# A change to a kernel

A Trainium2 kernel in Tile. Each change is traced through the code before it is run; then its result is given, and at the end why.

## The inputs

From the reference program:

~~~python
D_MODEL = 1024
BATCH = 1
SEQ = 128
DEPTH = 2
DEC_BATCH = 1
DEC_SEQ = 512
PAST_LEN = 128
GRID_W = 64
ROPE_THETA = 10000.0
Q_BLOCK = 128
EPS = 1e-6
MLA_HEADS = 8
MLA_NOPE = 64
MLA_ROPE = 32
MLA_V = 64
MLA_Q_LORA = 384
MLA_KV_LORA = 256
MLA_WIDTH = MLA_HEADS * MLA_V
MLA_SCALE = (MLA_NOPE + MLA_ROPE) ** -0.5
SWA_HEADS = 8
SWA_KV_HEADS = 2
SWA_DH = 64
SWA_WIDTH = SWA_HEADS * SWA_DH
WINDOW = 128
SWA_SCALE = SWA_DH ** -0.5
GDN_HEADS = 4
GDN_DK = 128
GDN_DV = 128
GDN_WIDTH = GDN_HEADS * GDN_DV
CONV_K = 3
GDN_CHUNK = 64
ATT_HEADS = 4
ATT_KV_HEADS = 2
ATT_DH = 128
ATT_WIDTH = ATT_HEADS * ATT_DH
ATT_SCALE = ATT_DH ** -0.5
L0_SPLIT = (MLA_Q_LORA, MLA_KV_LORA, MLA_ROPE, MLA_WIDTH, SWA_WIDTH, SWA_KV_HEADS * SWA_DH, SWA_KV_HEADS * SWA_DH, SWA_WIDTH)
L1_SPLIT = (GDN_HEADS * (2 * GDN_DK + GDN_DV), 2 * GDN_HEADS, 2 * GDN_HEADS, GDN_WIDTH, ATT_WIDTH, ATT_KV_HEADS * ATT_DH, ATT_KV_HEADS * ATT_DH, ATT_WIDTH)
L0_COLS = sum(L0_SPLIT)
NEG = -1e30
~~~

The reference program's inputs, by name, type and shape:

~~~text
x_prompt: float32 [1, 128, 1024]
x_sample: float32 [1, 512, 1024]
cache_l0_mla_ckv: float32 [1, 128, 256]
cache_l0_mla_krope: float32 [1, 128, 32]
cache_l0_swa_k: float32 [1, 128, 2, 64]
cache_l0_swa_v: float32 [1, 128, 2, 64]
state_l1_gdn: float32 [1, 2, 4, 128, 128]
cache_l1_attn_k: float32 [1, 128, 2, 128]
cache_l1_attn_v: float32 [1, 128, 2, 128]
c: float32 [1, 1024]
c_ctx: float32 [1024]
w_mod0: float32 [1024, 3072]
b_mod0: float32 [3072]
ln0: float32 [1024]
w_in0: float32 [1024, 2464]
mla_q_norm: float32 [384]
w_uq: float32 [384, 768]
mla_kv_norm: float32 [256]
w_ukv: float32 [256, 1024]
swa_sink: float32 [8]
w_out0: float32 [1024, 1024]
w_mod1: float32 [1024, 3072]
b_mod1: float32 [3072]
ln1: float32 [1024]
w_in1: float32 [1024, 3600]
gdn_conv: float32 [3, 1536]
gdn_a_log: float32 [2, 4]
gdn_dt_bias: float32 [2, 4]
gdn_norm: float32 [128]
att_q_norm: float32 [128]
att_k_norm: float32 [128]
w_out1: float32 [1024, 1024]
ln_f: float32 [1024]
~~~

## The kernel

This version passes the check below. Parts that the changes do not touch are left out, as marked.

~~~python
import math
from contextlib import ExitStack
import numpy as np
import concourse.bass as bass
import concourse.tile as tile
from concourse import mybir
from concourse._compat import with_exitstack
from concourse.masks import make_identity
F32 = mybir.dt.float32
F32R = mybir.dt.float32r
AF = mybir.ActivationFunctionType
ALU = mybir.AluOpType
# ... lines 13 to 17 left out
NTOK = 640
NT = 5
EPS = 1e-6
NEG = -1e30
MLA_SCALE = 96 ** -0.5
SWA_SCALE = 64 ** -0.5
ATT_SCALE = 128 ** -0.5
# ... lines 25 to 32 left out
class Kern:
    def __init__(self, ctx, tc, io):
        self.ctx, self.tc, self.nc, self.io = ctx, tc, tc.nc, io
        self.n = 0
        self.dve_share = 2
    def pool(self, name, bufs=1, space=None, ctx=None, side=None):
        kw = {} if space is None else {"space": space}
        if space is not DRAM:
            kw["reuse_waits"] = "tile"
        if side is not None:
            kw["side"] = side
        return (ctx or self.ctx).enter_context(self.tc.tile_pool(name=name, bufs=bufs, **kw))
    def t(self, pool, shape, tag, dt=F32, bufs=None):
        self.n += 1
        kw = {} if bufs is None else {"bufs": bufs}
        return pool.tile(list(shape), dt, tag=tag, name=f"{tag}_{self.n}", **kw)
    def setup(self):
# ... lines 50 to 52 left out
        self.dram = self.pool("dram", space=DRAM)
# ... lines 54 to 58 left out
    def banks(self, ctx, **roles):
        self.n += 1
        self.ps = self.pool(f"ps_{self.n}", space=PSUM, ctx=ctx)
        self.roles = roles
        for r in roles:
            self.acc2() if r == "S2" else self.acc1(r)
    def acc2(self):
        return self.t(self.ps, [128, 2, 512], "S2", bufs=self.roles["S2"])
    def acc1(self, role="tr"):
        if role not in self.roles:
            self.nb = getattr(self, "nb", 0) + 1
            role = ("sc", "tr", "sc", "tr", "sc", "o")[self.nb % 6]
        return self.t(self.ps, [128, 512], role, bufs=self.roles[role])
    def ranked(self, rank):
        def deco(f):
            def g(*a):
                with self.tc.high_priority(rank):
                    return f(*a)
            return g
        return deco
    def blk(self, role="tr"):
        return self.acc1(role).rearrange("p (a b) -> p a b", b=128)
    def load(self, out, src, eng=None):
        return (eng or self.nc.sync).dma_start(out=out, in_=src)
# ... lines 83 to 89 stand in the diff
        nc.tensor.matmul(out, ah, bh, start=start, stop=False)
        nc.tensor.matmul(out, ah, bl, start=False, stop=False)
        nc.tensor.matmul(out, al, bh, start=False, stop=stop)
    def transpose(self, out, in_):
        p = in_.shape[0]
        self.nc.tensor.transpose(out, in_, self.ident[:p, :p])
    def rstd(self, out, ssq, n):
        nc = self.nc
        w = out.shape[1]
        nc.gpsimd.tensor_scalar(out=out, in0=ssq, scalar1=1.0 / n, scalar2=EPS, op0=ALU.mult, op1=ALU.add)
        nc.gpsimd.tensor_tensor(out=out, in0=out, in1=self.nhalf[:, :w], op=ALU.pow)
    def sumsq(self, out, src, junk):
        self.nc.scalar.activation(out=junk, in_=src, func=AF.Square, accum_out=out)
    def unit(self, src, shape, whl=None):
        raw = self.t(self.wraw, [128] + shape, "wraw")
        self.load(raw, src)
        if isinstance(whl, tuple):
            hi, lo = whl
        else:
            hi = self.t(whl or self.whl, [128] + shape, "whi", F32R)
            lo = self.t(whl or self.whl, [128] + shape, "wlo", F32R)
        self.nu = getattr(self, "nu", 0) + 1
        self.split(raw, hi, lo, self.nc.gpsimd if self.nu % 3 == 0 else self.nc.vector)
        return hi, lo
    def unit_in(self, src, raw, hi, lo, eng):
        a, b = src.shape[1:]
        raw, hi, lo = (v[:, 0:a * b].rearrange("p (a b) -> p a b", b=b) for v in (raw, hi, lo))
        self.load(raw, src)
        self.split(raw, hi, lo, eng)
        return hi, lo
    def proj_tok(self, name, n, hT, use, order="k", us=None, pre=None):
        hh, hl = hT
# ... lines 122 to 153 left out
    def proj_col(self, src, hT, use):
        hh, hl = hT
        us = [self.unit(src[i], [4, 128]) for i in range(2)]
        ps = [self.acc1("pj")[:, 0:320] for _ in range(2)]
        for i in range(2):
            wh, wl = us[i]
            for f in range(2):
                r = slice(f * 320, f * 320 + 320)
                for k in range(4):
                    kk = 4 * i + k
                    self.mm3(ps[f], (wh[:, k, :], wl[:, k, :]), (hh[:, kk, r], hl[:, kk, r]), kk == 0, kk == KD - 1)
        use(ps)
# ... lines 166 to 169 left out
        self.sc = self.t(self.const, [128, 8, 32], "sc")
# ... lines 171 to 213 left out
    def mod_gate(self, m, c, role="tr"):
        mp = self.acc1(role)
        bias = self.t(m["pool"], [128, 256], "bmg", bufs=1)
        self.load(bias, self.io[f"bmg{m['l']}"][c])
        self.gemv_mm(m, self.io[f"w_mod{m['l']}"][4 + c], mp)
        ms = self.t(m["pool"], [128, 256], "ms", bufs=2)
        self.nc.vector.tensor_tensor(out=ms, in0=mp[:, 0:256], in1=bias, op=ALU.add)
        for k in range(2):
            for f in range(2):
                r = 32 * (2 * k + f)
                self.load(m["gate"][k, :, 512 * c + 256 * f:512 * c + 256 * f + 256], ms[r:r + 2, :])
# ... lines 225 to 232 left out
    def xhat(self, x, junk):
# ... lines 234 to 236 left out
        rs = self.t(self.small, [128, 1], "rs")
# ... lines 238 to 253 left out
    def softmax(self, S, shape, pool, scale, l, tag="P"):
# ... lines 255 to 260 left out
        src = S
# ... lines 262 to 265 left out
    def factors(self, L, rd, pool, tag="rB", bufs=1):
# ... lines 267 to 275 left out
        nh = n // NT
# ... lines 277 to 288 left out
    def layer0(self, m0, m1):
        nc, io = self.nc, self.io
        cact, cin, csw = ExitStack(), ExitStack(), ExitStack()
        cps = ExitStack()
        self.banks(cps, pj=5, tr=3)
# ... lines 294 to 330 left out
        hT = [Blocks(half(i + "0"), half(i + "1")) for i in "hl"]
# ... lines 332 to 335 left out
        def use_ta(t, ps):
# ... lines 337 to 344 left out
            rs = self.t(self.small, [128, 1], "rs")
# ... lines 346 to 398 left out
        def use_qk(j):
            def use(ps):
                X = self.t(tmp, [128, NTOK], "tX", bufs=3)
                for f in range(2):
                    self.evac(X[:, f * 320:f * 320 + 320], ps[f])
                if j == 4:
                    pt = self.acc1()
                    self.transpose(pt[:, 0:128], X[:, 0:128])
                    ko = self.t(tmp, [128, 128], "kbo")
                    for h in range(2):
                        nc.vector.tensor_copy(ko[:, 64 * h:64 * h + 64].rearrange("p (a x i) -> p x a i", a=2, x=2),
                                              pt[:, 64 * h:64 * h + 64].rearrange("p (x a i) -> p x a i", a=2, x=2))
                    self.load(io["swa_k"], ko)
                Xs = self.t(tmp, [128, NTOK], "Xs")
                for q in range(4):
                    self.load(Xs[32 * q:32 * q + 32, :], X[32 * (q ^ 1):32 * (q ^ 1) + 32, :])
                nc.vector.tensor_tensor(out=X, in0=X, in1=rb[:, 0, :], op=ALU.mult)
                nc.gpsimd.tensor_tensor(out=Xs, in0=Xs, in1=rb[:, 1, :], op=ALU.mult)
                nc.vector.tensor_tensor(out=X, in0=X, in1=Xs, op=ALU.add)
                if j < 4:
                    for g in range(2):
                        r, ro = slice(64 * g, 64 * g + 64), slice(64 - 64 * g, 128 - 64 * g)
                        self.split(X[r], qB[g][r, j, :], qB[g][ro, j, :], nc.gpsimd if g >= 1 else nc.vector)
                else:
                    Xv = X.rearrange("p (a b) -> p a b", b=128)
                    for g in range(2):
                        r = slice(64 * g, 64 * g + 64)
                        self.split(Xv[r, 0:1], kB[g][0][r, 0:1, :], kB[g][1][r, 0:1, :])
                        self.split(Xv[r, 1:5], kB[g][0][r, 2:6, :], kB[g][1][r, 2:6, :])
                        for i in range(2):
                            self.load(kB[g][i][64 - 64 * g:128 - 64 * g], kB[g][i][r], nc.gpsimd)
# ... lines 430 to 433 left out
        def use_tb(t, ps):
# ... lines 435 to 438 left out
            rs = self.t(self.small, [128, 1], "rs")
# ... lines 440 to 476 left out
        def use_z(z, j):
            def use(ps):
                for f in range(2):
                    nc.scalar.activation(out=z[:, j, f * 320:f * 320 + 320], in_=ps[f], func=AF.Silu)
# ... lines 481 to 511 left out
        cps = ExitStack()
        self.banks(cps, S2=2, pj=1, tr=2, o=1)
        self.dve_share = 2
        ptp = self.pool("swaPT", bufs=2, ctx=csw, side="right")
        KS = {0: (1, 4), 1: (1, 5), 2: (3, 7), 3: (4, 7)}
# ... lines 517 to 523 left out
        def swa_scores(j, u):
# ... lines 525 to 527 left out
            for q in ((0, 1) if u == 0 else (2, 3, 4)):
                S = self.acc2()
                if q == 4:
                    k0, k1, qs = 0, 1, slice(0, 128)
                else:
                    k0, k1 = KS[q]
# ... lines 534 to 557 left out
        def swa_values(j, u, Ps):
            o = self.acc1("o")
            q0 = 2 * u
# ... lines 561 to 589 left out
        def z_raw(j):
            def use(ps):
                for f in range(2):
                    self.evac(zA[:, j, f * 320:f * 320 + 320], ps[f])
# ... lines 594 to 596 left out
        def mla_setup():
            flat = lambda v: v.rearrange("p a b -> p (a b)")
# ... lines 599 to 613 left out
        def col3(w, cols, x, nk, half, use, wide=False):
# ... lines 615 to 620 left out
        def heads_q(j):
            Qj = Q[j % 2]
            def use_q(r, ps):
                for e in range(2):
                    p = slice(64 * e, 64 * e + 64)
                    self.split(ps[p], Qj[e][p, 0, r], Qj[e][p, 1, r])
            col3(uq[j // 2], slice((j % 2) * 128, (j % 2) * 128 + 128), cqT, 3, 320, use_q, j == 0)
            for e in range(2):
                r0 = 64 if e == 0 else 32
# ... lines 630 to 637 left out
        uq, uk, uv, Q, K = [], [], [], [], []
# ... lines 639 to 654 left out
        with cm:
# ... lines 656 to 659 left out
            V = self.t(vp, [128, 6, 512], "V")
            @self.ranked(50)
            def scores(j, u):
# ... lines 663 to 665 left out
                for q in (2 * u, 2 * u + 1):
                    qs = slice(128 + 128 * q, 256 + 128 * q)
                    for e in range(2):
                        Qe, Ke = Q[j % 2][e][0:96 + 32 * e], K[j % 2][e][0:96 + 32 * e]
                        S = self.acc2()
# ... lines 671 to 675 left out
                if u == 1:
                    for e in range(2):
                        Qe, Ke = Q[j % 2][e][0:96 + 32 * e], K[j % 2][e][0:96 + 32 * e]
                        S = self.acc2()[:, 0, :]
# ... lines 680 to 682 left out
            def values(j, u, Ps):
                o = self.acc1("o")
                hc = [slice((2 * j + e) * 64, (2 * j + e) * 64 + 64) for e in range(2)]
                rr = [slice(64 * e, 64 * e + 64) for e in range(2)]
# ... lines 687 to 744 left out
    def out_proj(self, l, yT, m, use_x, xsrc, pool, order=range(NT), mid=None):
# ... lines 746 to 748 left out
        for c in range(2):
# ... lines 750 to 753 left out
            for t in order:
# ... lines 755 to 760 left out
                ps = self.acc1("pj")
                for n, k in enumerate((4, 5, 6, 7, 0, 1, 2, 3)):
# ... lines 763 to 769 left out
    def layer1(self, m1, hT, chT, cps, wraw, whl, us_a):
        nc, io = self.nc, self.io
        c1 = ExitStack()
        self.dve_share = 2
        act = self.pool("l1act", ctx=c1)
        qD = [self.t(act, [128, 4, NTOK], f"qD{i}", F32R) for i in "hl"]
        kD = [self.t(act, [128, 2, 768], f"kD{i}", F32R) for i in "hl"]
        vD = [self.t(act, [128, 6, 256], f"vD{i}", F32R) for i in "hl"]
        KQ = self.t(act, [128, 2, 4, NTOK], "KQ")
        Vn = self.t(act, [128, NT, 512], "Vn")
        gab = self.t(act, [128, NT, 16], "gab")
        gc = self.t(act, [128, 2, NT, 4], "gc")
        sc = {k: self.t(act, [128, 2, NT, 4], f"s_{k}") for k in ("beta", "egc", "negc", "egl", "kdec")}
        rq = self.t(act, [128, NT, 4], "rq")
        zc_d = self.t(self.dram, [NT, 128, 512], "zc_d")
        zd_d = self.t(self.dram, [4, 128, NTOK], "zd_d")
# ... lines 786 to 792 stand in the diff
        self.wraw = wraw
        self.whl = whl
        wm = self.pool("wmod1", bufs=2, ctx=right, side="right")
        self.wmod = lambda: self.t(wm, [128, 512], "wmod")
        tmp = self.pool("l1tmp", bufs=2, ctx=right, side="right")
        t26 = lambda n=NTOK + 3: self.t(tmp, [128, NTOK + 3], "t26", bufs=6)[:, :n]
# ... lines 799 to 801 left out
        gqa = self.t(rp, [128, 128], "gqa")
        self.load(gk, io["att_k_norm"].partition_broadcast(128))
        self.load(gqa, io["att_q_norm"].partition_broadcast(128))
        rD = self.t(rp, [128, 2, 4, 64], "ropeD")
        self.load(rD, io["c_ropeD"])
        vc = t26(256)
        self.load(vc, io["cache_attn_v"])
        self.split(vc, vD[0][:, 5, :], vD[1][:, 5, :])
        ck = self.t(rp, [128, 2, 128], "ckd")
        self.load(ck, io["cache_attn_kT"])
        self.split(ck, kD[0][:, :, 640:768], kD[1][:, :, 640:768])
        def norm_rope(t, ps, nh, g):
            n = nh * 128
            q = t26(n)
            qv = q.rearrange("p (h d) -> p h d", d=128)
            pv = ps[:, :n].rearrange("p (h d) -> p h d", d=128)
            ss = self.t(self.small, [128, 4], "ssq4")[:, :nh]
            for h in range(nh):
                self.sumsq(ss[:, h:h + 1], pv[:, h, :], qv[:, h, :])
            self.rstd(ss, ss, 128)
            nc.vector.tensor_tensor(out=qv, in0=pv, in1=ss.unsqueeze(2).to_broadcast([128, nh, 128]), op=ALU.mult)
            nc.gpsimd.tensor_tensor(out=qv, in0=qv, in1=g.unsqueeze(1).to_broadcast([128, nh, 128]), op=ALU.mult)
            if t == 0:
                return q
            r, w = t26(n), t26(n)
            q5, r5, w5 = (v.rearrange("p (h a x i) -> p h a x i", a=2, x=2, i=32) for v in (q, r, w))
            for a in range(2):
                c = rD[:, 0, t - 1, 32 * a:32 * a + 32].unsqueeze(1).unsqueeze(1).to_broadcast([128, nh, 2, 32])
                s = rD[:, 1, t - 1, 32 * a:32 * a + 32].unsqueeze(1).to_broadcast([128, nh, 32])
                nc.vector.tensor_tensor(out=r5[:, :, a], in0=q5[:, :, a], in1=c, op=ALU.mult)
                for x in range(2):
                    nc.gpsimd.tensor_tensor(out=w5[:, :, a, x], in0=q5[:, :, a, 1 - x], in1=s, op=ALU.mult)
                nc.vector.tensor_tensor(out=r5[:, :, a, 0], in0=r5[:, :, a, 0], in1=w5[:, :, a, 0], op=ALU.subtract)
                nc.vector.tensor_tensor(out=r5[:, :, a, 1], in0=r5[:, :, a, 1], in1=w5[:, :, a, 1], op=ALU.add)
            return r
        @self.ranked(-50)
        def to_T(src, nh, dst, cs):
            pt = self.blk()
            for h in range(nh):
                self.transpose(pt[:, h, :], src[:, h * 128:(h + 1) * 128])
            self.split(pt[:, 0:nh, :], dst[0][:, :, cs], dst[1][:, :, cs])
# ... lines 843 to 849 left out
        cg = ExitStack()
        gp = self.pool("gpre", ctx=cg)
# ... lines 852 to 883 left out
        for d in range(2):
            nc.vector.tensor_copy(sc["beta"][:, d], z[:, :, 4 * d:4 * d + 4])
# ... lines 886 to 889 left out
        fl = lambda v: v.rearrange("p d n h -> p (d n h)")
        nc.vector.tensor_copy(fl(gc), pg[:, 0:40])
        nc.scalar.activation(out=fl(sc["egc"]), in_=pg[:, 0:40], func=AF.Exp)
        nc.scalar.activation(out=fl(sc["egl"]), in_=pg[:, 40:80], func=AF.Exp)
        nc.vector.tensor_scalar(out=fl(sc["negc"]), in0=fl(sc["egc"]), scalar1=-1.0, scalar2=None, op0=ALU.mult)
        kd = self.t(gp, [128, 40], "kd")
        nc.vector.tensor_tensor(out=kd, in0=pg[:, 40:80], in1=fl(gc), op=ALU.subtract)
        nc.scalar.activation(out=fl(sc["kdec"]), in_=kd, func=AF.Exp)
        pt = self.acc1()
# ... lines 899 to 908 stand in the diff
            xp = t26()
            for z in (0, 129, 642):
                nc.gpsimd.memset(xp[:, z:z + 1], 0.0)
            nc.scalar.copy(xp[:, 1:129], ps[0][:, 0:128])
            nc.vector.tensor_copy(xp[:, 130:322], ps[0][:, 128:320])
            nc.scalar.copy(xp[:, 322:642], ps[1])
            y = t26()[:, 0:641]
# ... lines 916 to 919 left out
        def silu2(o, y):
            nc.scalar.activation(out=o[:, 0:128], in_=y[:, 0:128], func=AF.Silu)
            nc.scalar.activation(out=o[:, 128:640], in_=y[:, 129:641], func=AF.Silu)
        def nat(src):
            r = []
            for n0, nn in ((0, 1), (1, 4)):
                pv = self.blk()
                for i in range(nn):
                    self.transpose(pv[:, i, :], src[:, (n0 + i) * 128:(n0 + i + 1) * 128])
                r.append((n0, nn, pv[:, 0:nn, :]))
            return r
        def use_conv(c, h):
            def use(ps):
                xp, y = conv(ps, c)
                junk = self.t(tmp, [128, 128], "junk", bufs=1)
                if c < 4:
                    silu2(KQ[:, 1, h, :], y)
                    sq = xp[:, 0:NTOK]
                    nc.scalar.activation(out=sq, in_=KQ[:, 1, h, :], func=AF.Square)
                    pv = self.acc1()
                    for n in range(NT):
                        nc.tensor.matmul(pv[:, n:n + 1], sq[:, n * 128:n * 128 + 128], ones[:, 0:1], start=True, stop=True)
                    nc.vector.tensor_copy(rq[:, :, h], pv[:, 0:NT])
                    return
                o = xp[:, 0:NTOK]
                silu2(o, y)
                if c >= 8:
                    for n0, nn, pv in nat(o):
                        nc.vector.tensor_copy(Vn[:, n0:n0 + nn, h * 128:(h + 1) * 128], pv)
                    return
                ssk = self.t(self.small, [128, NT], "ssk")
                pvs = nat(o)
                for n0, nn, pv in pvs:
                    for i in range(nn):
                        self.sumsq(ssk[:, n0 + i:n0 + i + 1], pv[:, i, :], junk)
                self.rstd(ssk, ssk, 1)
                Kn = y[:, 0:NTOK]
                Kv = Kn.rearrange("p (a b) -> p a b", b=128)
                for n0, nn, pv in pvs:
                    nc.vector.tensor_tensor(out=Kv[:, n0:n0 + nn], in0=pv,
                                            in1=ssk[:, n0:n0 + nn].unsqueeze(2).to_broadcast([128, nn, 128]), op=ALU.mult)
                self.load(kn_d[h], Kv)
                for n0, nn, pv in nat(Kn):
                    self.evac(KQ[:, 0, h, n0 * 128:(n0 + nn) * 128].rearrange("p (a b) -> p a b", b=128), pv)
            return use
        Dms = {}
# ... lines 966 to 978 stand in the diff
                for i in range(nn):
                    cs = slice((n0 + i) * 128, (n0 + i) * 128 + 128)
                    nc.tensor.matmul(g[:, i], KQ[:, 0, h, cs], KQ[:, :, h, cs], start=True, stop=True)
                G.append((n0, nn, g))
            for d in range(2):
                Dm = Dms[h][:, d]
                Lt = self.t(gp, [128, NT, 128], "LA", bufs=3)
                At = self.t(gp, [128, NT, 128], "LA", bufs=3)
                for n0, nn, g in G:
                    for i in range(nn):
                        n = n0 + i
                        nc.vector.scalar_tensor_tensor(out=Lt[:, n, :], in0=g[:, i, 0, :], scalar=sc["beta"][:, d, n, h:h + 1],
# ... lines 991 to 1093 stand in the diff
                                         start=True, stop=True, tile_position=(w * f, w * g))
                for f, g in prs:
                    nc.vector.tensor_copy(M1[sl(g), :, sl(f)], ps[sl(g), :, sl(f)])
                yield
                for f, g in prs:
                    for h in range(4):
# ... lines 1100 to 1106 stand in the diff
                                             start=True, stop=True, tile_position=(w * g, w * g))
                    for f, g in prs:
                        nc.scalar.activation(out=Tn[sl(g), :, sl(f)], in_=p2[sl(g), :, sl(f)], func=AF.Copy, scale=-1.0)
                    yield
# ... lines 1111 to 1116 stand in the diff
        seen = set()
        S0 = []
        for d in range(2):
            S = self.t(op, [128, 4, 128], f"S{d}", bufs=2)
            self.load(S, io["state"][d])
            S0.append(S)
        gn = self.t(op, [128, 128], "gnorm")
        self.load(gn, io["gdn_norm"].partition_broadcast(128))
        def bc(v, d, n):
            return v[:, d, n, :].unsqueeze(2).to_broadcast([128, 4, 128])
        def add_o(n, v, eng):
            if n in seen:
                eng.tensor_tensor(out=O[n], in0=v, in1=O[n], op=ALU.add)
# ... lines 1130 to 1132 left out
        def step(d, n, S, last):
# ... lines 1134 to 1136 left out
            self.load(flat(At), A_d[d, n])
            if S is not None:
                ks = self.blk("sc")
                for h in range(4):
                    nc.tensor.matmul(ks[:, h, :], KQ[:, 0, h, cs], S[:, h, :], start=True, stop=True)
                yield
                R = self.t(tp, [128, 4, 128], "R0")
                for h in range(4):
                    nc.vector.scalar_tensor_tensor(out=R[:, h, :], in0=ks[:, h, :], scalar=sc["negc"][:, d, n, h:h + 1],
                                                   in1=Vv[:, h, :], op0=ALU.mult, op1=ALU.add)
                qs = self.blk("sc")
# ... lines 1148 to 1161 left out
            S2 = None
            if not last or S is None:
                Kd = self.t(tp, [128, 4, 128], "Kd")
                self.load(Kd, kn_d[:, :, n, :].rearrange("h p e -> p h e"))
                nc.gpsimd.tensor_tensor(out=Kd, in0=Kd, in1=bc(sc["kdec"], d, n), op=ALU.mult)
                sn = self.blk("sc")
                for h in range(4):
                    nc.tensor.matmul(sn[:, h, :], Kd[:, h, :], vn[:, h, :], start=True, stop=True)
                yield
                S2 = self.t(op, [128, 4, 128], f"S{d}", bufs=2)
                if S is None:
                    nc.scalar.copy(S2, sn)
                else:
                    for h in range(4):
                        nc.vector.scalar_tensor_tensor(out=S2[:, h, :], in0=S[:, h, :], scalar=sc["egl"][:, d, n, h:h + 1],
                                                       in1=sn[:, h, :], op0=ALU.mult, op1=ALU.add)
            av = self.blk("sc")
            for h in range(4):
                nc.tensor.matmul(av[:, h, :], At[:, h, :], vn[:, h, :], start=True, stop=True)
            yield
            add_o(n, av, nc.vector)
            if S is None:
                self.load(io["gdn_state"][d].rearrange("h k e -> k h e"), S2)
            else:
                S0[d] = S2
        def done(n):
            ss = self.t(self.small, [128, 4], "sso")
            junk = self.t(tp, [128, 128], "ojunk", bufs=1)
            z = self.t(tp, [128, 4, 128], "zc")
            self.load(flat(z), zc_d[n])
            for h in range(4):
                nc.scalar.activation(out=junk, in_=O[n][:, h, :], func=AF.Square, scale=rq[:, n, h:h + 1], accum_out=ss[:, h:h + 1])
            self.rstd(ss, ss, 128)
            nc.vector.tensor_tensor(out=ss, in0=ss, in1=rq[:, n, :], op=ALU.mult)
            nc.gpsimd.tensor_tensor(out=z, in0=z, in1=gn.unsqueeze(1).to_broadcast([128, 4, 128]), op=ALU.mult)
# ... lines 1197 to 1211 stand in the diff
                run(*lv(i + 2))
            if i == 2:
                done(2)
                done(3)
        run(*st(4))
        for n in (1, 4, 0):
            done(n)
        rd = self.t(self.dram, [4, NT, 128], "rdA")
        pp = self.pool("attP", bufs=7, ctx=ca, side="right")
        ptp = self.pool("attPT", bufs=2, ctx=ca, side="right")
        @self.ranked(-25)
        def scores(h):
            g = h // 2
            Ps = []
            L = self.t(self.small, [128, NT], "La", bufs=2)
            for q in range(4):
                S = self.acc2()
                qs = slice(128 + 128 * q, 256 + 128 * q)
                for (a, b) in ((0, 0), (0, 1), (1, 0)):
                    for f in range(2):
                        nc.tensor.matmul(S[:, f, 0:320], qD[a][:, h, qs], kD[b][:, g, 128 + 320 * f:448 + 320 * f],
                                         start=(a + b == 0), stop=(a == 1))
                Ps.append(self.softmax(S[:, :, 0:320], [2, 320], pp, ATT_SCALE, L[:, 1 + q:2 + q]))
            S = self.acc2()[:, 0, :]
            self.mm3(S[:, 0:128], [a[:, h, 0:128] for a in qD], [a[:, g, 0:128] for a in kD], True, True)
            return Ps, self.softmax(S[:, 0:128], [128], pp, ATT_SCALE, L[:, 0:1], tag="P0"), L
        nxt = scores(0)
        for h in range(4):
            g = h // 2
            Ps, P0, L = nxt
            rB = self.factors(L, rd[h], ptp)
# ... lines 1243 to 1247 left out
            for s in range(5):
# ... lines 1249 to 1252 left out
                self.split(pt, *x)
                self.mm3(o, [v[:, 1 + s, g * 128:g * 128 + 128] for v in vD], x, s == 0, s == 4)
# ... lines 1255 to 1257 left out
            x = [self.t(ptp, [128, 128], f"PS{i}", F32R, bufs=1) for i in "hl"]
            self.split(pt[:, 0:128], *x)
            o = self.acc1("o")
            self.mm3(o[:, 0:128], [v[:, 0, g * 128:g * 128 + 128] for v in vD], x, True, True)
            self.gated(o, z, slice(0, 128))
            nc.gpsimd.tensor_tensor(out=z, in0=z, in1=rB, op=ALU.mult)
            self.split(z, yA[0][:, h, :], yA[1][:, h, :], nc.gpsimd)
        cs_.close()
        ca.close()
        yG = [self.t(act, [128, 4, NTOK], f"qD{i}", F32R) for i in "hl"]
        def late(n):
            pv = self.blk()
# ... lines 1270 to 1272 left out
            self.split(pv, yG[0][:, :, cs], yG[1][:, :, cs])
        xs = {(t, c): self.t(up, [128, 512], f"U{c}{t}") for t in range(NT) for c in range(2)}
        w1 = [self.t(act, [128, 2, 512], f"kD{i}", F32R) for i in "hl"]
        w2 = self.t(act, [128, 4, 2, 512], "KQ", F32R)
        c1.push(cps.pop_all())
        return yG, yA, late, c1, xs, tuple(w1), w2, lp, self.t(act, [128, 2, 1024], "Vn")
def build(ctx, tc, io, stop=None):
    K = Kern(ctx, tc, io)
    nc = K.nc
    K.setup()
    K.mods_setup()
# ... lines 1284 to 1290 stand in the diff
    chT, cps = ExitStack(), ExitStack()
    K.banks(cps, pj=5, tr=3)
    hp = K.pool("l1h", ctx=chT, side="right")
    hT = [K.t(hp, [128, 8, NTOK], f"hU{i}", F32R) for i in "hl"]
    with ExitStack() as cw:
        K.wraw = K.pool("wraw2", bufs=2, ctx=cw)
        K.whl = K.pool("whl2", bufs=4, ctx=cw)
        xp = K.pool("xh1", bufs=2, ctx=cw)
        wa = K.pool("whl1", bufs=5, ctx=chT, side="right")
        wr = K.pool("wraw1", bufs=2, ctx=chT, side="right")
        us_a = []
        def mid():
            us_a.extend(K.unit(io["w1a"][i], [2, 272], wa) for i in range(4))
        zt = K.t(xp, [128, 129], "zt", bufs=1)
# ... lines 1305 to 1313 stand in the diff
            K.sumsq(ssq, x, xh)
            rs = K.t(K.small, [128, 1], "rs")
            K.rstd(rs, ssq, D)
            nc.vector.tensor_scalar(out=xh, in0=x, scalar1=rs, scalar2=None, op0=ALU.mult)
            K.norm_T(t, xh, m1, hT, th)
        K.out_proj(0, [yT[0], yT[1]], m0, use_x, lambda t: io["x"][t], xp, mid=mid)
    cy.close()
    K.ctx = ctx
    yG, yA, late, c1, xs, w1, w2, lp, g = K.layer1(m1, hT, chT, cps, wr, wa, us_a)
    with ExitStack() as cw:
        K.wraw = K.pool("wraw3", bufs=2, ctx=cw, side="right")
        K.whl = K.pool("whl3", bufs=4, ctx=cw, side="right")
        fp = K.pool("fin", bufs=2, ctx=cw)
        g = K.gate(m1, fp, g)
        lnf = K.t(fp, [128, 1024], "lnf", bufs=1)
        K.load(lnf, io["ln_f"].partition_broadcast(128))
        y = lambda i, k, cs: (yG if k < 4 else yA)[i][:, k % 4, cs]
        ss = K.t(fp, [128, NT, 2], "ss", bufs=1)
        order = (2, 3, 1, 4, 0)
        for t in order:
# ... lines 1334 to 1336 left out
        pss = dict(zip(order, (pss[:, 0, :], pss[:, 1, :], *(K.acc1("sc") for _ in range(3)))))
# ... lines 1338 to 1341 left out
        for c in range(2):
# ... lines 1343 to 1350 left out
            for t in order:
# ... lines 1352 to 1364 left out
                if c == 1:
                    rs = K.t(K.small, [128, 1], "rs")
# ... lines 1367 to 1373 left out
def rope_cs(n_tok, rot):
    q = rot // 4
    inv = (np.float32(10000.0) ** (-np.arange(q, dtype=np.float32) / np.float32(q))).astype(np.float32)
    t = np.arange(n_tok)
    pos = np.stack([t // 64, t % 64], axis=-1).astype(np.float32)
    ang = pos[:, :, None] * inv
    return np.cos(ang).astype(np.float32), np.sin(ang).astype(np.float32)
def consts():
    o = {}
    f = np.float32
    c, s = rope_cs(512, 32)
    a = np.zeros((128, 2, 640), f)
    a[:, 0, :128] = 1.0
    cc, ss = c.reshape(512, 16).T, s.reshape(512, 16).T
    for h in range(8):
        a[16 * h:16 * h + 16, 0, 128:] = cc
        a[16 * h:16 * h + 16, 1, 128:] = ss
    o["c_ropeA"] = a
    o["c_ropeK"] = np.ascontiguousarray(np.stack([c, s]).reshape(2, 4, 128, 16).transpose(2, 0, 1, 3))
    c, s = rope_cs(512, 64)
    b = np.zeros((128, 2, 640), f)
    b[:, 0, :128] = 1.0
    cc, ss = c.reshape(512, 32).T, s.reshape(512, 32).T
    for q in range(4):
        b[32 * q:32 * q + 32, 0, 128:] = cc
        b[32 * q:32 * q + 32, 1, 128:] = -ss if q % 2 == 0 else ss
    o["c_ropeB"] = b
    c, s = rope_cs(512, 128)
    o["c_ropeD"] = np.ascontiguousarray(np.stack([c, s]).reshape(2, 4, 128, 64).transpose(2, 0, 1, 3))
    a_, b_ = np.arange(128)[:, None], np.arange(128)[None, :]
    lo = np.where(b_ - a_ >= 0, 0.0, NEG).astype(f)
    up = np.where(b_ - a_ <= 0, 0.0, NEG).astype(f)
    z = np.zeros((128, 128), f)
    o["c_mask"] = np.ascontiguousarray(np.stack([lo, up], axis=1))
    o["c_tri"] = np.ascontiguousarray(np.stack([a_ <= b_, a_ >= b_], axis=1).astype(f))
    o["c_ngm"] = np.ascontiguousarray(np.where(np.stack([a_ <= b_, a_ >= b_], axis=1), 0.0, NEG).astype(f))
    o["c_eye32"] = np.eye(32, dtype=f)
    o["c_zero"] = np.zeros((32, 2, 768), f)
    selT = np.zeros((128, 2, 2), f)
    for fh in range(2):
        for kk in range(2):
            for g in range(2):
                selT[32 * (2 * kk + fh) + g, fh, g] = 1.0
    o["c_selT"] = selT
    return o
def layout(inp):
    A = {k: np.asarray(v) for k, v in inp.items()}
    o = consts()
    cont = np.ascontiguousarray
    def tokw(w, kb=1):
        n = w.shape[1]
        return cont(w.reshape(8 // kb, kb, 128, n).transpose(0, 2, 1, 3))
    def colw(w):
        m = w.shape[1] // 128
        return cont(w.reshape(2, 4, 128, m, 128).transpose(3, 0, 2, 1, 4))
    def kw(w):
        k = w.shape[0] // 128
        return cont(w.reshape(k, 128, w.shape[1]).transpose(1, 0, 2))
    def vT(v):
        return cont(v.reshape(-1, 128).T)
    o["x"] = cont(np.concatenate([A["x_prompt"].reshape(1, 128, 1024), A["x_sample"].reshape(4, 128, 1024)]))
    o["cvec"] = cont(np.stack([A["c"].reshape(8, 128).T, A["c_ctx"].reshape(8, 128).T], axis=-1))
    for l in range(2):
        w = A[f"w_mod{l}"]
        w = np.concatenate([w[:, :2048].reshape(1024, 2, 4, 256).transpose(0, 2, 1, 3).reshape(1024, 2048), w[:, 2048:]], axis=1)
        o[f"w_mod{l}"] = cont(w.reshape(8, 128, 6, 512).transpose(2, 0, 1, 3))
        o[f"bmT{l}"] = cont(A[f"b_mod{l}"][:2048].reshape(2, 8, 128).transpose(2, 0, 1))
        b = np.zeros((2, 4, 32, 256), np.float32)
# ... lines 1442 to 1452 left out
    order = [0, 4, 1, 5, 2, 6, 3, 7]
# ... lines 1454 to 1499 left out
    io = {}
    for k, a in arrays.items():
        io[k] = nc.dram_tensor("in_" + k, a.shape, mybir.dt.from_np(a.dtype), kind="ExternalInput").ap()
    for k, s in {**OUTS, **dict(extra_outs)}.items():
        io[k] = nc.dram_tensor("out_" + k, s, F32, kind="ExternalOutput").ap()
# ... lines 1505 to 1517 left out
~~~

## The check

Each version is built for the chip and then run in the instruction-level simulator with its race detector on. The run must end, and the outputs must be finite and agree with the reference within bounds. A version can fail by a data race, a semaphore race, a deadlock, NaN or inf, wrong values, a read of memory that it has not written, or a refusal by the build. The simulator fills memory that was never written with NaN and refuses most reads of bytes that still belong to an earlier tile. Tile gives a tile its slot at its first write; tiles of one tag take their slots in the order in which the code first writes them, while other ready work may be reordered; a deadlock over slots is found when the kernel is built.

## Change 1, to the kernel above

~~~diff
--- before.py
+++ after.py
@@ -83,7 +83,9 @@
     def split(self, src, hi, lo, lo_eng=None):
         nc = self.nc
         self.last_hi = nc.scalar.activation(out=hi, in_=src, func=AF.Copy)
-        (lo_eng or nc.vector).tensor_tensor(out=lo, in0=src, in1=hi.bitcast(F32), op=ALU.subtract)
+        i = (lo_eng or nc.vector).tensor_tensor(out=lo, in0=src, in1=hi.bitcast(F32), op=ALU.subtract)
+        if lo_eng is not nc.gpsimd:
+            self.last_lo = i
     def mm3(self, out, lhs, rhs, start, stop):
         nc = self.nc
         (ah, al), (bh, bl) = lhs, rhs
@@ -786,7 +788,8 @@
         kn_d = self.t(self.dram, [4, 128, NT, 128], "kn_d")
         A_d = self.t(self.dram, [2, NT, 128, 512], "A_d")
         L_d = self.t(self.dram, [2, NT, 4, 129, 128], "L_d")
-        gc_d = self.t(self.dram, [2, NT, 4, 128], "gc_d")
+        LT_d = [self.t(self.dram, [2, NT, n, 128, 32], f"LT_d{n}") for n in (3, 1)]
+        gc_d = self.t(self.dram, [2, 4, NT, 128], "gc_d")
         ut_d = self.ut_d
         right = ExitStack()
         rp = self.pool("l1in", ctx=right, side="right")
@@ -899,10 +902,11 @@
         self.transpose(pt[0:40, 0:128], fl(gc))
         gcT = self.t(gp, [40, 128], "gcT")
         nc.vector.tensor_copy(gcT, pt[0:40, 0:128])
-        self.load(gc_d.rearrange("d n h c -> (d n h) c"), gcT)
-        def diag(x, d, r0=0, nr=32, c0=0, nc_=32):
+        for d in range(2):
+            self.load(gc_d[d].rearrange("h n c -> n h c"), gcT[20 * d:20 * d + 20])
+        def diag(x, d, r0=0, rs=1, nr=32):
             a = x[d]
-            return bass.AP(tensor=a.tensor, offset=a.offset + 128 * r0 + c0, ap=[[32 * 128 + 32, 16 * NT], [128, nr], [1, nc_]])
+            return bass.AP(tensor=a.tensor, offset=a.offset + 128 * r0, ap=[[4128, 4 * NT * a.shape[1]], [128 * rs, nr], [1, 32]])
         def full(x, d, n):
             return x[d, n, :, 0:128, :].rearrange("h s c -> s h c")
         def conv(ps, c):
@@ -966,13 +970,15 @@
         def decay(h):
             Dm = Dms[h] = self.t(gp, [128, 2, NT, 128], "Dm", bufs=2)
             for d in range(2):
-                self.load(Dm[:, d], gc_d[d, :, h, :].partition_broadcast(128))
+                self.load(Dm[:, d].rearrange("p n c -> p (n c)"), gc_d[d, h].rearrange("n c -> (n c)").partition_broadcast(128))
                 for n in range(NT):
                     nc.vector.scalar_tensor_tensor(out=Dm[:, d, n, :], in0=Dm[:, d, n, :], scalar=gc[:, d, n, h:h + 1], in1=ngm[:, d, :],
                                                    op0=ALU.subtract, op1=ALU.add)
             nc.scalar.activation(out=Dm, in_=Dm, func=AF.Exp)
-        @self.ranked(-200)
-        def gram(h):
+        def gram(h, rank=-200):
+            with self.tc.high_priority(rank):
+                gram_(h)
+        def gram_(h):
             G = []
             for n0, nn in ((0, 1), (1, 2), (3, 2)):
                 g = self.acc1().rearrange("p (n x c) -> p n x c", n=2, x=2)
@@ -991,103 +997,77 @@
                                                        in1=Dm[:, n, :], op0=ALU.mult, op1=ALU.mult)
                     nc.vector.tensor_tensor(out=At[:, n0:n0 + nn], in0=g[:, 0:nn, 1, :], in1=Dm[:, n0:n0 + nn], op=ALU.mult)
                 self.load(L_d[d, :, h, 0:128, :].rearrange("n s c -> s n c"), Lt)
+                LT = self.t(gp, [128, NT, 32], "LT", bufs=2)
+                for b in range(4):
+                    r = slice(32 * b, 32 * b + 32)
+                    if d == 1:
+                        nc.vector.transpose(out=LT[r], in_=Lt[r, :, r])
+                    else:
+                        nc.scalar.copy(LT[r], Lt[r, :, r])
+                self.load(LT_d[h // 3][d, :, h % 3].rearrange("n s c -> s n c"), LT)
                 self.load(A_d[d, :, :, h * 128:(h + 1) * 128].rearrange("n s c -> s n c"), At)
+        def sub(h0, nh, rs, Lb, Ub, w0):
+            np_ = 4 * nh * NT
+            for q in range(rs):
+                p = 2 * np_ * q
+                self.load(Lb[p:p + 2 * np_], LT_d[nh == 1].rearrange("d n h (b r) c -> (d n h b) r c", r=32))
+                k = -(-(32 - q) // rs)
+                self.load(Ub[p:p + 2 * np_, 0:k], io["c_eye32"][q::rs].partition_broadcast(2 * np_))
+            for c in range(31):
+                na, nn = c // rs + 1, 31 - c
+                w = w0[:, 0:na * nn].rearrange("p (r c) -> p r c", c=nn)
+                nc.vector.tensor_tensor(out=w, in0=Ub[:, 0:na, c:c + 1].to_broadcast([2 * np_ * rs, na, nn]),
+                                        in1=Lb[:, c:c + 1, c + 1:32].to_broadcast([2 * np_ * rs, na, nn]), op=ALU.mult)
+                nc.vector.tensor_tensor(out=Ub[:, 0:na, c + 1:32], in0=Ub[:, 0:na, c + 1:32], in1=w, op=ALU.subtract)
+            for q in range(rs):
+                k = -(-(32 - q) // rs)
+                for d in range(2):
+                    p = 2 * np_ * q + np_ * d
+                    self.load(diag(ut_d[nh == 1], d, q, rs, k), Ub[p:p + np_, 0:k])
         decay(0)
         decay(1)
-        for h in range(4):
-            for c in (4 + h, h, 8 + h):
-                self.proj_col(io["w1c"][c], hT, use_conv(c, h))
-            if h:
-                gram(h - 1)
-                if h < 3:
-                    decay(h + 1)
-            if h < 2:
-                self.mod_gate(m1, h, "pj")
-        gram(3)
-        rqf = rq.rearrange("p n h -> p (n h)")
-        self.rstd(rqf, rqf, 1)
-        nc.vector.tensor_scalar(out=rqf, in0=rqf, scalar1=ATT_SCALE, scalar2=None, op0=ALU.mult)
-        Lb = []
-        for d in range(2):
-            b = self.t(gp, [128, 2, NT, 128], "Dm", bufs=2).rearrange("p a b c -> p (a b c)")
-            Lb.append(b[0:80, 0:1024].rearrange("p (r c) -> p r c", c=32))
-            self.load(Lb[d], diag(L_d, d))
-        R0 = 12
-        parts = []
-        for d in range(2):
-            rows = [range(0, R0), range(R0, 32)] if d == 0 else [range(32 - R0, 32), range(0, 32 - R0)]
-            for e, (eng, rr) in enumerate(zip((nc.vector, nc.gpsimd), rows)):
-                Ub = (self.t(gp, [128, NT, 128], "LA", bufs=3).rearrange("p a b -> p (a b)")[0:80] if e else
-                      self.t(gp, [80, R0 * 32], f"Ub{d}")).rearrange("p (r c) -> p r c", c=32)
-                self.load(Ub, io["c_eye32"][rr[0]:rr[-1] + 1].partition_broadcast(80))
-                parts.append((d, eng, rr, Ub, self.t(gp, [80, (240, 121)[e]], f"wb{d}{e}")))
-        for i in range(31):
-            for d, eng, rr, Ub, w0 in parts:
-                c = i if d == 0 else 31 - i
-                r = [k - rr[0] for k in rr if (k <= c if d == 0 else k >= c)]
-                if not r:
-                    continue
-                r = slice(r[0], r[-1] + 1)
-                cc = slice(c + 1, 32) if d == 0 else slice(0, c)
-                nr, nn = r.stop - r.start, cc.stop - cc.start
-                w = w0[:, 0:nr * nn].rearrange("p (r c) -> p r c", c=nn)
-                eng.tensor_tensor(out=w, in0=Ub[:, r, c:c + 1].to_broadcast([80, nr, nn]),
-                                  in1=Lb[d][:, c:c + 1, cc].to_broadcast([80, nr, nn]), op=ALU.mult)
-                eng.tensor_tensor(out=Ub[:, r, cc], in0=Ub[:, r, cc], in1=w, op=ALU.subtract)
-        for d, eng, rr, Ub, _ in parts:
-            self.load(diag(ut_d, d, rr[0], len(rr)), Ub)
-        cg.close()
-        def use_q(t, ps):
-            r = norm_rope(t, ps, 4, gqa)
-            to_T(r, 4, qD, slice(t * 128, t * 128 + 128))
         def use_zc(t, ps):
             zz = t26(512)
             nc.scalar.activation(out=zz, in_=ps, func=AF.Silu)
             self.load(zc_d[t], zz)
-        self.proj_tok("w1z", 512, hT, use_zc)
-        self.proj_tok("w1q", 512, hT, use_q)
-        def use_v(t, ps):
-            self.split(ps[:, 0:256], vD[0][:, t, :], vD[1][:, t, :])
-            if t == 0:
-                vo = t26(256)
-                nc.scalar.copy(vo, ps[:, 0:256])
-                self.load(io["attn_v"], vo)
-        self.proj_tok("w1v", 256, hT, use_v, order="t")
-        def use_zd(j):
-            def use(ps):
-                zz = t26(NTOK)
-                for f in range(2):
-                    nc.scalar.activation(out=zz[:, f * 320:f * 320 + 320], in_=ps[f], func=AF.Silu)
-                self.load(zd_d[j], zz)
-            return use
-        for j in range(4):
-            self.proj_col(io["w1c"][12 + j], hT, use_zd(j))
-        right.close()
-        chT.close()
-        cps.close()
-        ypA = self.pool("l1yA", side="right")
-        yA = [self.t(ypA, [128, 4, NTOK], f"yA{i}", F32R) for i in "hl"]
-        cps = ExitStack()
-        self.banks(cps, S2=1, tr=2, o=1, sc=3)
-        self.dve_share = 2
+        def sub0():
+            sub(0, 3, 1, *(self.t(gp, [120, 32, 32], i) for i in ("Lb", "Ub")), self.t(gp, [120, 256], "wb"))
+        def sub1():
+            with self.tc.issue_after(self.last_lo.ins):
+                b = [self.t(gp, [128, 2, NT, 128], "Dm", bufs=2).rearrange("p a b c -> p (a b c)")[0:120] for _ in range(2)]
+                sub(3, 1, 3, b[1][:, 0:1024].rearrange("p (r c) -> p r c", c=32), b[0][:, 0:352].rearrange("p (r c) -> p r c", c=32),
+                    b[0][:, 352:])
+        do = {"k": lambda h: self.proj_col(io["w1c"][4 + h], hT, use_conv(4 + h, h)),
+              "q": lambda h: self.proj_col(io["w1c"][h], hT, use_conv(h, h)),
+              "v": lambda h: self.proj_col(io["w1c"][8 + h], hT, use_conv(8 + h, h)),
+              "m": lambda h: self.mod_gate(m1, h, "pj"), "g": lambda h: gram(h, 0 if h == 3 else -200), "d": decay,
+              "s": lambda p: sub1() if p else sub0(), "z": lambda _: self.proj_tok("w1z", 512, hT, use_zc)}
+        for e in "k0 q0 v0 m0 k1 q1 v1 g0 d2 m1 k2 q2 v2 g1 d3 k3 q3 g2 s0 v3 g3 z0 s1".split():
+            do[e[0]](int(e[1]))
+        rqf = rq.rearrange("p n h -> p (n h)")
+        self.rstd(rqf, rqf, 1)
+        nc.vector.tensor_scalar(out=rqf, in0=rqf, scalar1=ATT_SCALE, scalar2=None, op0=ALU.mult)
+        cg.close()
         lp = self.pool("glev", bufs=2, ctx=c1)
         up = self.pool("gU", ctx=c1)
         U = {(d, n): self.t(up, [128, 4, 128], f"U{d}{n}") for d in range(2) for n in range(NT)}
-        ca, cs_ = ExitStack(), ExitStack()
-        def level(d, n):
+        def level(d, n, *roles):
             Un = U[d, n]
             Tn = self.t(lp, [128, 4, 128], "Tn")
             Lt = self.t(lp, [128, 4, 128], "Ltl")
             M1 = self.t(lp, [128, 4, 128], "M1")
+            V, W = (Un, Tn) if d == 0 else (Tn, Un)
             self.load(Lt, full(L_d, d, n))
-            self.load(Un, full(ut_d, d, n))
-            nc.vector.transpose(out=flat(Tn), in_=flat(Un))
+            self.load(V[:, 0:3], full(ut_d[0], d, n))
+            self.load(V[:, 3:4], full(ut_d[1], d, n))
+            nc.vector.transpose(out=flat(W), in_=flat(V))
+            yield
             for w in (32, 64):
                 prs = [(0, 1), (2, 3)] if w == 32 else [(0, 1)]
                 if d == 1:
                     prs = [(b, a) for a, b in prs]
                 sl = lambda i: slice(w * i, w * i + w)
-                ps = self.blk("sc")
+                ps = self.blk(roles[0] if roles else "sc")
                 for f, g in prs:
                     for h in range(4):
                         nc.tensor.matmul(ps[sl(g), h, sl(f)], Lt[sl(f), h, sl(g)], Tn[sl(f), h, sl(f)],
@@ -1100,7 +1080,7 @@
                         nc.tensor.matmul(ps[sl(f), h, sl(g)], M1[sl(g), h, sl(f)], Un[sl(g), h, sl(g)],
                                          start=True, stop=True, tile_position=(w * g, w * f))
                 if w == 32:
-                    p2 = self.blk("sc")
+                    p2 = self.blk(roles[1] if roles else "sc")
                     for f, g in prs:
                         for h in range(4):
                             nc.tensor.matmul(p2[sl(g), h, sl(f)], Un[sl(g), h, sl(g)], M1[sl(g), h, sl(f)],
@@ -1111,6 +1091,46 @@
                 for f, g in prs:
                     nc.scalar.activation(out=Un[sl(f), :, sl(g)], in_=ps[sl(f), :, sl(g)], func=AF.Copy, scale=-1.0)
         flat = lambda v: v.rearrange("p a b -> p (a b)")
+        chunk = lambda d, i: 1 + i if d == 0 else 4 - i
+        def run(*gens):
+            gens = list(gens)
+            while gens:
+                gens = [g for g in gens if next(g, self) is None]
+        lv = lambda i, *r: [level(d, chunk(d, i) if i < 4 else 0, *r) for d in range(2)]
+        def use_q(t, ps):
+            r = norm_rope(t, ps, 4, gqa)
+            to_T(r, 4, qD, slice(t * 128, t * 128 + 128))
+        def use_v(t, ps):
+            self.split(ps[:, 0:256], vD[0][:, t, :], vD[1][:, t, :])
+            if t == 0:
+                vo = t26(256)
+                nc.scalar.copy(vo, ps[:, 0:256])
+                self.load(io["attn_v"], vo)
+        def use_zd(j):
+            def use(ps):
+                zz = t26(NTOK)
+                for f in range(2):
+                    nc.scalar.activation(out=zz[:, f * 320:f * 320 + 320], in_=ps[f], func=AF.Silu)
+                self.load(zd_d[j], zz)
+            return use
+        pre, done_lv = {}, []
+        def preload(i):
+            pre[i] = lv(i, "tr", ("pj"))
+            for g in pre[i]:
+                next(g)
+        do.update({"q": lambda _: self.proj_tok("w1q", 512, hT, use_q), "v": lambda _: self.proj_tok("w1v", 256, hT, use_v, order="t"),
+                   "Z": lambda j: self.proj_col(io["w1c"][12 + j], hT, use_zd(j)), "p": preload, "L": lambda i: (run(*pre.pop(i)), done_lv.append(i))})
+        for e in "q0 v0 Z0 Z1 p0 Z2 Z3".split():
+            do[e[0]](int(e[1]))
+        right.close()
+        chT.close()
+        cps.close()
+        ypA = self.pool("l1yA", side="right")
+        yA = [self.t(ypA, [128, 4, NTOK], f"yA{i}", F32R) for i in "hl"]
+        cps = ExitStack()
+        self.banks(cps, S2=1, tr=2, o=1, sc=3)
+        self.dve_share = 2
+        ca, cs_ = ExitStack(), ExitStack()
         op = self.pool("gscan", ctx=c1)
         tp = self.pool("gstmp", bufs=2, ctx=cs_)
         O = [self.t(op, [128, 4, 128], f"O{n}") for n in range(NT)]
@@ -1197,15 +1217,10 @@
             for h in range(4):
                 nc.vector.scalar_tensor_tensor(out=O[n][:, h, :], in0=O[n][:, h, :], scalar=ss[:, h:h + 1], in1=z[:, h, :],
                                                op0=ALU.mult, op1=ALU.mult)
-        chunk = lambda d, i: 1 + i if d == 0 else 4 - i
-        def run(*gens):
-            gens = list(gens)
-            while gens:
-                gens = [g for g in gens if next(g, self) is None]
-        lv = lambda i: [level(d, chunk(d, i) if i < 4 else 0) for d in range(2)]
         st = lambda i: [step(d, chunk(d, i) if i < 4 else 0, S0[d] if i < 4 else None, i >= 3) for d in range(2)]
-        run(*lv(0))
-        run(*lv(1))
+        for i in range(2):
+            if i not in done_lv:
+                run(*(pre.pop(i) if i in pre else lv(i)))
         for i in range(4):
             run(*st(i))
             if i < 3:
@@ -1284,7 +1299,7 @@
     mp = K.pool("mods")
     m0, m1 = K.mods(0, mp), K.mods(1, mp)
     x1 = K.t(K.dram, [NT, 128, 1024], "x1d")
-    K.ut_d = K.t(K.dram, [2, NT, 4, 129, 128], "ut_d")
+    K.ut_d = [K.t(K.dram, [2, NT, n, 129, 128], f"ut_d{n}") for n in (3, 1)]
     cy = ExitStack()
     K.ctx = cy
     yT = K.layer0(m0, m1)
@@ -1305,9 +1320,10 @@
         nc.gpsimd.memset(zt, 0.0)
         def use_x(t, x):
             with K.tc.issue_after(K.load(x1[t], x).ins):
-                fl = K.ut_d.rearrange("d n h s c -> (d n h s c)").rearrange("(p i x) -> p i x", p=128, x=516)
-                for y in range(2):
-                    K.load(fl[:, 2 * t + y, :].rearrange("p (a b) -> p a b", b=129), zt.unsqueeze(1).to_broadcast([128, 4, 129]))
+                for u in K.ut_d:
+                    nh = u.shape[2]
+                    fl = u.rearrange("d n h s c -> (d n h s c)").rearrange("(p i x) -> p i x", p=128, x=2 * nh * 129)
+                    K.load(fl[:, t, :].rearrange("p (a b) -> p a b", b=129), zt.unsqueeze(1).to_broadcast([128, 2 * nh, 129]))
             th = K.t(xp, [128, 1024], "th1")
             xh = K.t(xp, [128, 1024], "xh")
             ssq = K.t(K.small, [128, 1], "ssq")
~~~

### Trace

1. The hunks, in order.
- `split`: records `last_lo`, the last non-GpSimd subtract.
- New DRAM `LT_d` ([2,5,3,128,32] and [2,5,1,128,32]); `gc_d` becomes [d,h,n,c].
- `gc_d` is stored per d; `diag` gains a row step and a block count.
- `decay` loads a flat row; `gram` takes a rank.
- `gram_` adds `LT` (bufs=2); `sub` replaces the solve; tags `Lb`, `Ub`, `wb`, reused `Dm`; new order string; pools `glev`, `gU` open earlier; `level` gains roles, V/W and a first `yield`.
- `p2` takes `roles[1]`.
- `preload`, second order string, bank switch moved here.
- The scan resumes `pre`.
- `ut_d` splits into n=3 and n=1 tensors.
- Zero fill per tensor.

2. `gc_d`. `gcT` rows are (d n h), so rows 20d..20d+19 are (n h). The destination `"h n c -> n h c"` walks the same order. `decay` reads `gc_d[d, h]` as 640 contiguous floats into `Dm[:, d]` [128,640], with the same values as before.

3. Zero fill. For nh=3: 2·5·3·129·128 = 495360 = 128·3870, x = 774, so i = 5, and t = 0..4 covers it; 774 = 6·129. For nh=1: 165120 = 128·1290, x = 258, i = 5. Both tensors are zeroed completely.

4. `diag`. One head is 129·128 = 16512 = 4·4128 elements, so stride 4128 steps block b to row 32b, column 32b, and rolls to the next head after 4 blocks. `x[d].shape[1]` is nh, giving 60 or 20 blocks, which equals `np_`. With rs=3, k = 11, 11, 10 for q = 0, 1, 2; the last rows are 30, 31, 29, all below 32.

5. `LT`. For d=0, `Lt[r, :, r]` is copied onto the same partitions, [32,5,32]. For d=1 `nc.vector.transpose` works on 32×32 blocks, which the Trainium skill's "VectorE: DVE Perf Modes" gives as that engine's transpose; each n is one block, starting at partitions 0, 32, 64, 96. All four b write, so `LT` is complete before its store. The index gives h=0..2 → `LT_d[0][d,:,h]`, h=3 → `LT_d[1][d,:,0]`. `sub0` is traced after g0, g1, g2, and `sub1` after g3, so every byte read has a writer.

6. Does the unified solve give the old values? The old d=0 step updated columns c+1.. from row c of L, on rows k ≤ c, giving the inverse of the unit upper block. The old d=1 step ran backwards on a lower block. Transposed, that block is upper, and the forward solve gives the transposed inverse. In `level`, d=1 loads into `Tn` and transposes into `Un`; since `Tn` is blockwise `Un` transposed, this matches. The diagonal of L is never read (`c + 1:32`).

7. `sub0`: np_ = 60, 120 partitions, order (d n h b), matching `diag` at p = 60d. The largest `na * nn` = (c+1)(31−c) is 16·16 = 256 at c=15, and `wb` is 256. At c=30, na = 31, inside 32 rows. Both inputs start at partition 0.

8. `sub1`: np_ = 20, p = 0, 40, 80, 120 partitions. `Ub` has 352/32 = 11 rows; `w0` has 1280−352 = 928 columns against a peak of 6·16 = 96. Group q=2 gets k = 10: `io["c_eye32"][2::3]` is rows 2..29, so `Ub[80:120, 0:10]` is loaded and row 10 of partitions 80..119 is not. Is row 10 read? na = c//3+1 is 1 at c=0, 6 at c=15, 10 at c=27..29, and 11 at c=30. At c=30 the multiply reads `Ub[:, 0:11, 30:31]` on all 120 partitions, that is column 350 of `b[0]` on partitions 80..119. No instruction writes that under `b[0]`: the earlier subtracts cover rows 0..9 only, and `w` starts at column 352.

9. What those bytes hold. `b[0]` has tag `Dm`, bufs=2. d0, d1, d2, d3 take slots alternately, and each `decay` writes all [128,1280]. The new tile takes a slot released by `Dms[2]` or `Dms[3]`, so columns 320..351 on partitions 80..119 still belong to that earlier tile. The simulator refuses such a read. The value would never be stored (`Ub[p:p + np_, 0:k]` with k=10), but the read itself is the failure, on every schedule that reaches c=30.

10. Slot order for `Dm`. d2 is traced after g0 and d3 after g1, so each waits only on an earlier gram. In `sub1`, `b[1]` is first written (the `Lb` load) before `b[0]`; the readers of `Dms[2]` and `Dms[3]`, g2 and g3, are traced earlier, so both slots come free. `issue_after(last_lo)` points at a split traced before `sub1`, in z0 or earlier, which needs nothing from `sub1`; the edge runs forward. `gram_` needs `KQ[:, :, h]`: g2 follows k2, q2, and g3 follows k3, q3.

11. PSUM roles. `preload(0)` runs each generator to the first `yield`, which precedes any `self.blk`. They resume after `banks(cps, S2=1, tr=2, o=1, sc=3)`. `("pj")` is the string "pj"; it is not a role then, so `acc1` falls back to the sc/tr/o rotation. With "tr" at 2 bufs, d=0 and d=1 each hold one `ps`. The first p2 could fall on "tr" while its own `ps` is still unread until after the next `yield`, depending on `nb % 6`. `nb` may already be advanced: `proj_col`'s `acc1("pj")` falls back only where "pj" is absent, and it is present in every printed earlier `banks`. With nb=0, d=0's p2 is index 1, "tr". Its matmuls wait for a "tr" slot; d=0's `ps` is released only by the final scalar copy, traced after the `Tn` activation that reads p2. d=1's `ps` awaits its second matmuls, traced after p2's on TensorE, and its final copy comes later still.

12. Is step 11 a cycle? `ps` of d=0 is released by `activation(out=Un[sl(f), :, sl(g)], in_=ps...)`. It depends on the second matmuls, already issued, and on a write-after-read of `Un`: p2's matmuls read `Un[sl(g), h, sl(g)]`, a different region from `Un[sl(f), :, sl(g)]`. If tracking is by region, the scheduler may reorder that ready copy first and free the slot. If it is by tile, d=0's `ps` cannot be released before p2 has run, and p2 needs the slot of d=1's `ps`. Other uses of the fallback lie in lines left out, so a cycle stays possible only.

13. Space. `glev` (3 tags·2·2 KiB = 12 KiB) and `gU` (20 KiB) now open after `cg.close()` but while `right` and `chT` live. `gp` is freed first and held more than 30 KiB (`Dm` 10, `LA` 7.5, `Lb`, `Ub` 8, others). `gp` itself grows by about 7 KiB; the total cannot be formed. These pools sit on the default side, with `c1`, closed late. Whether `chT` or `right` hold a default-side pool beneath them: the printed ones are `side="right"`.

14. Weighing. A build refusal for space or the "tr" deadlock would come first but neither is shown for certain. The read of `Ub` row 10 on partitions 80..119 at c=30 in `sub1` follows from printed lines on every schedule. The forecast is a refused read of bytes that still belong to an earlier `Dm` tile.

Verdict before the run: it reads memory that it has not written, or goes out of bounds (chance of passing: 10 in 100).

### Result

The version read memory that it had not written, or went out of bounds.

~~~text
RuntimeError: Attempt to read data for sbuf tensor Dm_1323_6841 (id: 917) accessed memory that's potentially conflicting with
  - Dm_1226_6210 (line 48, 
~~~

## Trying a fix

Steps 8 and 9 found it. `Dm_1323_6841` (id 917) is the tile read, fitting `b[0]`; `Dm_1226` belongs to the conflicting earlier tile. The q=2 group never loads `Ub` row 10 on partitions 80..119. Supplying that padding row keeps the unified solve and its stores.

~~~diff
--- before.py
+++ after.py
@@ -1014,4 +1014,6 @@
                 k = -(-(32 - q) // rs)
                 self.load(Ub[p:p + 2 * np_, 0:k], io["c_eye32"][q::rs].partition_broadcast(2 * np_))
+                if k < -(-32 // rs):
+                    self.load(Ub[p:p + 2 * np_, k:k + 1], io["c_eye32"][0:1].partition_broadcast(2 * np_))
             for c in range(31):
                 na, nn = c // rs + 1, 31 - c
~~~

Only q=2 in `sub1` has k=10 below 11, so one extra load fills row 10 on partitions 80..119. Columns 30 and 31 of that padding row are zero, and it is never stored. No space is added and `b[1]` is still written first. The build reached the simulator, so space and the feared slot cycle held once. A later race or wrong value in the moved levels remains the main risk. Chance of passing: 80 in 100.

The patched version passed the check.

The pass confirms that, with one extra load in `sub1`, every read that the simulator checks has a writer; the patched version was not run on a chip. It gives the read a writer and keeps the whole change. By the code the stored rows are the same with and without the extra load, so the patch quiets the check and changes no output. `sub0`, with k=32, needs no such row. The forecast's "space and the feared slot cycle held once" is wrong about the cycle: the finished build shows that space sufficed and that no slot deadlock occurred.

## Why change 1 failed

The deciding rule is the check's: most reads of an earlier tile's bytes, this VectorE multiply's among them, are refused, even where the result is never stored. The old solve loaded every row of each `Ub` part whole, so no instruction read past its loads. By the code only the checker objects: each row is updated from itself and `Lb`, and the store takes `0:k`, so the stale row reaches no output (chip not run).

The trace in hindsight. Steps 8 and 9 decided it. One figure is false on recount, though the forecast does not rest on it: step 13 says that `gp` grows by about 7 KiB. Per partition the new `Lb`, `Ub`, `wb` and `LT` take 4 + 4 + 1 + 1.25 = 10.25 KiB, and the old `Ub0`, `Ub1` and four `wb` tiles that they replace took about 5.8 KiB, so the growth is about 4.4 KiB. Its "more than 30 KiB" for `gp` needs tiles from lines left out, since the printed ones come to about 28 KiB. The build finished and the simulator started, which settles the space doubt of step 13 and the "tr" slot cycle of steps 11 and 12 for this build. The patched version keeps the same roles and pools and also built, and its agreement with the reference supports the solve argument of step 6 in the simulator. Steps 11 to 13 rested on left-out lines (`nb`, pool totals) and on unknown tracking granularity, and said so.

To carry over. When rows are dealt over partition groups with unequal counts, compare each group's loaded row count with the largest row range that a shared instruction reads over all partitions, above all where the tile takes a reused tag's slot.
